# A change to a kernel

A Trainium2 kernel in raw Bass. Each change is traced through the code before it is run; then its result is given, and at the end why.

## The inputs

From the reference program:

~~~python
D_MODEL = 1024
BATCH = 1
SEQ = 512
DEPTH = 1
GRID_W = 64
NA_WIDTH = D_MODEL // 2
NA_HEADS = 8
NA_HEAD_DIM = NA_WIDTH // NA_HEADS
WIN_ROWS_MAX = 8
WIN_COLS = 16
POOL_WIDTH = D_MODEL - NA_WIDTH
POOL_WINDOWS = (2, 4, 8, 16)
POOL_GROUPS = len(POOL_WINDOWS)
POOL_GROUP_DIM = POOL_WIDTH // POOL_GROUPS
MIX_WIDTH = NA_WIDTH + POOL_WIDTH
IN_WIDTH = 3 * NA_WIDTH + POOL_WIDTH
D_FF = -(-8 * D_MODEL // (3 * 256)) * 256
EPS = 1e-6
HEAD_DIM = 64
N_HEADS = 8
N_KV_HEADS = 2
GROUP = N_HEADS // N_KV_HEADS
WINDOW = 128
BLOCK = 128
ATTN_SCALE = HEAD_DIM ** -0.5
ATTN_WIDTH = N_HEADS * HEAD_DIM
KV_WIDTH = N_KV_HEADS * HEAD_DIM
CONV_GROUPS = 8
CONV_WIDTH = CONV_GROUPS * 64
CONV_K = 3
IN_WIDTH_2 = ATTN_WIDTH + 2 * KV_WIDTH + 3 * CONV_WIDTH + 2 * D_MODEL
D_FF_2 = 2816
FFN_CONV_K = 3
NORM_EPS = 1e-5
_drawn_inputs = setup_inputs
def setup_inputs(seed=0):
    out = dict(first_inputs(seed))
    for name, value in second_inputs(seed + 1).items():
        if name != "x":
            out[name + "_2"] = value
    return out
def setup_inputs(seed=0):
    import zlib
    import numpy as np
    out = dict(_drawn_inputs(seed))
    spreads = {}
    factors = {'norm1_g': 3.579,
     'q_norm_g': 8.0,
     'k_norm_g': 8.0,
     'rpb': 5.164,
     'pool_scale': 4.05,
     'norm2_g': 3.542,
     'mix_norm_2': 3.828,
     'b_in_2': 3.375,
     'sinks_2': 64.0,
     'ffn_norm_2': 23.24,
     'final_norm_2': 7.721}
    for name, (base, spread) in spreads.items():
        noise = np.random.default_rng([zlib.crc32(name.encode()), seed]).standard_normal(out[name].shape)
        drawn = base * np.exp(spread * noise) if base else spread * noise
        out[name] = __import__('jax').numpy.asarray(drawn.astype(out[name].dtype))
    for name, factor in factors.items():
        out[name] = (out[name] * factor).astype(out[name].dtype)
    return out
~~~

## The kernel

This version passes the check below. Parts that the changes do not touch are left out, as marked.

~~~python
from contextlib import ExitStack
import concourse.bass as bass
from concourse import mybir
ALU = mybir.AluOpType
ACT = mybir.ActivationFunctionType
F32 = mybir.dt.float32
F32R = mybir.dt.float32r
AX_X = mybir.AxisListType.X
P = 128
MASKED = -1e30
def two_blocks(
    nc, x, norm1_g, w_in, q_norm_g, k_norm_g, rpb, w_pool, pool_scale, w_out, norm2_g, w_gate, w_up,
    w_down, mix_norm_2, w_in_2, b_in_2, sinks_2, conv_w_2, w_attn_branch_2, w_conv_branch_2,
    w_out_2, ffn_norm_2, w_up_2, ffn_conv_w_2, w_down_2, final_norm_2, out,
):
    T, D = x.shape[1], x.shape[2]
    KC = D // P
    NT = T // P
    F = w_gate.shape[2]
    FC = F // P
# ... lines 21 to 23 left out
    HEADS, HD = 8, 64
    GRID = 64
    ROWS = T // GRID
    RB, CB = rpb.shape[2], rpb.shape[3]
    UNITS = 16
    IN1 = 0
    OUT1 = IN1 + 2 * D // 256
# ... lines 31 to 37 left out
    with ExitStack() as ctx:
        def sb(name, shape, dt=F32):
            return ctx.enter_context(nc.sbuf_tensor(name, shape, dt))
        def sem(name):
            return ctx.enter_context(nc.semaphore(name))
        ps = ctx.enter_context(nc.psum_tensor("ps", [P, 8, 512], F32))
# ... lines 44 to 51 left out
        rs = sb("rs", [P, T])
        rms = sb("rms", [P, T])
        sq_sum = sb("sq_sum", [P, T])
        sq = sb("sq", [P, 2, T])
        ident = sb("ident", [P, P])
        ones = sb("ones", [P, P])
        head_ones = sb("head_ones", [P, P])
        eps = sb("eps", [P, 3])
        w_pool_sb = sb("w_pool_sb", [P, 4, P])
# ... lines 61 to 76 left out
        mid = sb("mid", [P, 14400])
# ... lines 78 to 100 left out
        def col(name, i=0):
            return vec[:, bass.ds(vec_of[name] + i, 1)]
        x_in = mid[:, 0:NT * D].rearrange("p (t d) -> p t d", t=NT)
        q1 = mid[:, 0:2048].rearrange("p (a t) -> p a t", a=4)
        k1 = mid[:, 2048:4096].rearrange("p (a t) -> p a t", a=4)
        v1 = mid[:, 4096:6144].rearrange("p (j c) -> p j c", j=4)
        bias = mid[:, 6144:10240]
        p1 = mid[:, 10240:11264].rearrange("p (b s) -> p b s", b=2)
        pt1 = mid[:, 11264:12288].rearrange("p (b s) -> p b s", b=2)
        PAD = 8
        U = T + 2 * PAD
        u_pad = mid[:, 12288:12288 + 2 * U].rearrange("p (b s) -> p b s", b=2)
        win = mid[:, 12288 + 2 * U:12288 + 4 * U].rearrange("p (b s) -> p b s", b=2)
# ... lines 114 to 121 stand in the diff
        v2_t = mid[:, 3584:4096]
        p2 = mid[:, 4096:5120].rearrange("p (b s) -> p b s", b=2)
        pt2 = mid[:, 5120:6144].rearrange("p (b s) -> p b s", b=2)
        cb = mid[:, 6144:8192].rearrange("p (a t) -> p a t", a=4)
        cc = mid[:, 8192:10240].rearrange("p (a t) -> p a t", a=4)
        CZ = T + 4
        cz = mid[:, 10240:10240 + 2 * CZ].rearrange("p (b s) -> p b s", b=2)
# ... lines 129 to 137 left out
        x_landed = [[sem(f"x_landed{t}{e}") for t in range(NT)] for e in range(2)]
# ... lines 139 to 145 left out
        bias_landed = sem("bias_landed")
        pool_w_landed = sem("pool_w_landed")
# ... lines 148 to 150 left out
        mm_done = sem("mm_done")
        evacuated = sem("evacuated")
        const_step = sem("const_step")
        bias_cleared = sem("bias_cleared")
        bias_ready = sem("bias_ready")
# ... lines 156 to 164 left out
        sum_cleared = sem("sum_cleared")
        sq_added = sem("sq_added")
# ... lines 167 to 170 left out
        qk_squared = sem("qk_squared")
        qk_summed = sem("qk_summed")
        qk_rooted = sem("qk_rooted")
        qk_inverted = sem("qk_inverted")
        qk_ready = sem("qk_ready")
        v_turned = sem("v_turned")
        v_ready = sem("v_ready")
# ... lines 178 to 188 left out
        heads_ready = sem("heads_ready")
# ... lines 190 to 194 left out
        pool_ready = sem("pool_ready")
# ... lines 196 to 228 left out
        def bank(n, m):
            return ps[:, (2 * (n % 2) if n >= 0 else 6) + m, :]
# ... lines 231 to 238 left out
        def squares_before(r):
            return NT + KC * (r - 1) if r else 0
        FIRST = HALF // 2
        SPAN = UNITS + 3
        def beside(first, count, units):
            steps = [(n, m, k) for n in range(first, first + count) for m in range(2)
# ... lines 245 to 258 stand in the diff
        CONV_PART = {IN2 + 3: (0, 0), IN2 + 4: (1, 0), IN2 + 5: (2, 0),
                     IN2 + 6: (1, 1), IN2 + 7: (2, 1), IN2 + 8: (0, 1)}
        def ends(part):
            return [u for u, steps in enumerate(BESIDE2) for n, m, k in steps
# ... lines 263 to 279 left out
        def inner(ap):
            return ap.rearrange("p (w x) -> p w x", x=GRID)[:, :, 8:56].rearrange("p w (b c) -> p b w c", c=16)
        def border(ap):
            return ap.rearrange("p (w e c) -> p w e c", e=8, c=8)[:, :, 0:8:7, :]
        def rows_up(ap, dim):
            dims = [list(d) for d in ap.ap]
            offset = ap.offset + (ROWS - 1) * dims[dim][0]
            dims[dim][0] = -dims[dim][0]
            return bass.AP(ap.tensor, offset, dims)
        def inner_q(ap):
            return rows_up(ap[:, P:T].rearrange("p (b c w) -> p b w c", b=3, c=16), 2)
        def border_q(ap):
            return rows_up(ap[:, 0:P].rearrange("p (e c w) -> p w e c", e=2, c=8), 1)
# ... lines 293 to 296 left out
        block = ctx.enter_context(nc.Block())
        @block.sync
        def _(sp):
            def load_x(e):
                c = slice(e * D // 2, (e + 1) * D // 2)
                for t in range(NT):
                    sp.dma_start(x_in[:, t, c], x[0, t * P:(t + 1) * P, c]).then_inc(x_landed[e][t], 16)
            def load(n, s, srcs, chunks=KC):
                for m, src in enumerate(srcs):
                    if not static(n) or n >= 2:
                        sp.wait_ge(w_lo_ready, 2 * n + m - 3)
                    sp.dma_start(
                        w_stage[:, s, m * HALF:(m + 1) * HALF].rearrange("p (k c) -> p k c", c=P)[:, 0:chunks, :],
                        src.rearrange("(k p) c -> p k c", p=P)).then_inc(w_landed[s][m], 16)
            def cols(w, c):
                return w[:, bass.ds(c, P)]
            def load_pairs(n0, panels, w, c0):
                with sp.Fori(0, panels // 2) as i:
                    for j in range(2):
                        c = c0 + i * 512 + j * 256
                        load(n0 + 2 * i + j, (n0 + j) % 2, [cols(w, c), cols(w, c + P)],
                             w.shape[0] // P)
# ... lines 319 to 325 left out
            def load_first(k0, signals):
                for m in range(2):
                    sp.dma_start(
                        w_stage[:, 0, m * HALF + k0 * P:m * HALF + k0 * P + FIRST].rearrange("p (k c) -> p k c", c=P),
                        cols(w_in[0][k0 * P:k0 * P + FIRST, :], m * P).rearrange("(k p) c -> p k c", p=P))\
                      .then_inc(signals[m], 16)
            load_x(0)
# ... lines 333 to 339 stand in the diff
                for e in range(2):
                    sp.dma_start(vec_rows[Q_ROW + i:Q_ROW + i + 1, 0, e * HD:(e + 1) * HD], g)\
# ... lines 342 to 358 stand in the diff
                load(IN2 + i, (IN2 + i) % 2, [cols(w_in_2[0], 256 * p), cols(w_in_2[0], 256 * p + P)])
            def load_branches(n, s, c):
                load(n, s, [cols(w_attn_branch_2[0], c), cols(w_conv_branch_2[0], c)], 4)
            def load_gates(n, s, c):
                load(n, s, [cols(w_in_2[0], c + 2304), cols(w_in_2[0], c + 2304 + D)])
# ... lines 364 to 369 left out
            sp.wait_ge(merged_ready, KC)
# ... lines 371 to 373 left out
            for t in range(NT):
                for half, done in enumerate((y_act, y_vec)):
                    sp.wait_ge(done, t + 1)
                    sp.dma_start(out[0, t * P:(t + 1) * P, y_half(half)], y_out[:, t, y_half(half)])\
                      .then_inc(out_landed, 16)
            sp.wait_ge(out_landed, 16 * 2 * NT)
        @block.gpsimd
        def _(pool):
            def select(ap, in_, base, pattern, mult, cmp=ALU.is_ge, fill=MASKED):
                return pool.affine_select(out=ap, in_=in_, compare_op=cmp, fill=fill, base=base,
                                          pattern=pattern, channel_multiplier=mult)
            def low_part(n, s):
                for m in range(2):
                    pool.wait_ge(w_hi_ready, 2 * n + m + 1)
                    c = slice(m * HALF, (m + 1) * HALF)
                    pool.tensor_tensor(w_lo[:, s, c], w_stage[:, s, c], low_of(w_hi[:, s, c]),
                                       ALU.subtract).then_inc(w_lo_ready, 1)
            pool.memset(ident[:, :], 0.0).then_inc(const_step, 1)
            pool.wait_ge(const_step, 1)
            select(ident[:, :], ident[:, :], 0, [[-1, P]], 1, ALU.not_equal, 1.0).then_inc(const_step, 1)
            pool.memset(eps[:, 0:1], 1e-6)
            pool.memset(eps[:, 1:2], 1e-5)
            pool.memset(ones[:, :], 1.0)
            pool.memset(head_ones[:, :], 0.0).then_inc(const_step, 1)
            pool.wait_ge(const_step, 3)
# ... lines 399 to 428 stand in the diff
                    pool.memset(inv_edge[:, g, 0, w:8], 0.5 / w)
                pool.memset(inv_edge[:, g, 1, 0:9 - w], 0.5 / w)
                for i in range(w):
# ... lines 432 to 435 left out
            pool.memset(mask2[:, 0, P:2 * P], 0.0)
            pool.memset(mask2[:, 1, :], 0.0).then_inc(edge_ready, 1)
            pool.wait_ge(edge_ready, 1)
# ... lines 439 to 444 stand in the diff
            low_part(PANELS - 1, (PANELS - 1) % 2)
        @block.scalar
        def _(act):
# ... lines 448 to 452 left out
            def high_part(n, s, m, read=None):
                act.wait_ge(w_landed[s][m], 8 * n - 8 * s + 16)
                if read is not None:
                    act.wait_ge(mm_done, 2 * read + m + 1)
                elif not static(n) or n >= 2:
                    act.wait_ge(mm_done, 2 * n + m - 3)
                c = slice(m * HALF, (m + 1) * HALF)
                act.activation(w_hi[:, s, c], w_stage[:, s, c], ACT.Copy).then_inc(w_hi_ready, 1)
            def ahead(n, s, blocks=(0, 1)):
                if not static(n) or n + 2 < PANELS:
                    for m in blocks:
                        high_part(n + 2, s, m)
            def norm_chunk(r, m, par, gain):
                act.activation(chunk(h_hi, m), chunk(xT, m), ACT.Copy, scale=col(gain, m)).then_inc(x_scaled, 1)
                if r or m >= 2:
                    wait_apart(sq_added, squares_before(r) + m - 1)
                act.activation(sq[:, par, :], chunk(xT, m), ACT.Square).then_inc(x_squared, 1)
            def norm_root(r):
                act.wait_ge(norm_summed, r + 1)
                e = 0 if r < 2 else 1
                act.activation(rms[:, :], ps[:, 4, :], ACT.Sqrt, scale=1.0 / D,
                               bias=eps[:, e:e + 1]).then_inc(norm_rooted, 1)
            act.wait_ge(const_step, 3)
            act.activation(eps[:, 2:3], eps[:, 0:1], ACT.Copy, scale=float(HD)).then_inc(eps_ready, 1)
# ... lines 477 to 481 left out
            for m in range(KC):
                act.wait_ge(x_ready, m + 1)
                act.activation(chunk(h_hi, m), chunk(xT, m), ACT.Copy, scale=col("norm1", m)).then_inc(x_scaled, 1)
# ... lines 485 to 489 left out
            high_part(1, 1, 1)
            for t in range(NT):
                for e in range(2):
# ... lines 493 to 524 stand in the diff
                    q = probs(p, u)[:, i * 256:(i + 1) * 256]
                    act.activation(q, q, ACT.Exp, scale=-1.0, bias=neg_max[:, u % 2, i:i + 1],
                                   accum_out=exp_sum[:, u % 2, i:i + 1]).then_inc(exp_done, 1)
            def copy_pt(u, pt):
                act.wait_ge(probs_turned, u + 1)
                if u >= 2:
                    act.wait_ge(pv_done, u - 1)
                act.activation(pt[:, u % 2, :], ps[:, 6, :], ACT.Copy).then_inc(pt_ready, 1)
# ... lines 533 to 538 stand in the diff
                    a = (u - 6) // 4
                    act.wait_ge(pv_done, 4 * a + 4)
                    act.activation(inner(chunk(g_hi, a)), inner_q(ps[:, 7, :]), ACT.Copy)
                    act.activation(border(chunk(g_hi, a)), border_q(ps[:, 7, :]), ACT.Copy).then_inc(heads_hi, 1)
                for n, m, k in BESIDE1[u]:
# ... lines 544 to 550 left out
            def update_norm(n0, r, gain):
                with act.Fori(0, 2) as i:
                    for j in range(2):
                        n = n0 + 2 * i + j
                        for e in range(2):
                            m = 4 * i + 2 * j + e
                            ahead(n, (n0 + j) % 2, [e])
                            wait_apart(evacuated, 2 * n + e + 1)
                            norm_chunk(r, m, e, gain)
            def ffn(base, r, second):
                done = FC if second else 0
                for gi, (n0, nd, f0, nf) in enumerate(ffn_plan(base)):
                    if gi == 0:
                        norm_root(r)
                    with act.Fori(0, nf // 2) as i:
                        for j in range(2):
# ... lines 567 to 571 left out
                            wait_apart(evacuated, 2 * n + 1)
                            if second:
                                c = f0 + j + 2 * i
                                act.activation(gate, f_in[:, j, 2:2 + T], ACT.Copy,
                                               scale=col("fconv2", c)).then_inc(f_tap_act, 1)
                                wait_apart(evacuated, 2 * n + 2)
                                act.activation(up, f_in[:, 2 + j, 2:2 + T], ACT.Copy,
                                               scale=col("fconv2", c + FC)).then_inc(f_tap_act, 1)
# ... lines 580 to 627 left out
            def gate_pair(m, behind=2):
                for e in range(2):
                    wait_apart(evacuated, 2 * MIX2 + 4 * m + behind + 1 + e)
                    act.activation(gates[:, e, :], gates[:, e, :], ACT.Sigmoid,
                                   bias=col("b_in", 18 + KC * e + m)).then_inc(gate_done, 1)
# ... lines 633 to 658 left out
            act.wait_ge(y_part[0], NT)
# ... lines 660 to 662 left out
            for t in range(NT):
# ... lines 664 to 666 left out
                act.activation(rms_col[:, t:t + 1], y_sq[:, 1, t:t + 1], ACT.Sqrt,
                               bias=y_bias[:, t:t + 1]).then_inc(y_rooted, 1)
# ... lines 669 to 673 left out
        def _(dve):
            def take_in(n, m, par, out):
                dve.wait_ge(mm_done, 2 * n + m + 1)
                dve.tensor_tensor(out, bank(par, m), rs[:, :], ALU.mult).then_inc(evacuated, 1)
            def add_squares(r, m, squares):
                dve.wait_ge(x_squared, squares_before(r) + m + 1)
                if not static(m) or m:
                    dve.wait_ge(sq_added, squares_before(r) + m)
                dve.wait_ge(sum_cleared, r)
                dve.tensor_tensor(sq_sum[:, :], sq_sum[:, :], squares, ALU.add).then_inc(sq_added, 1)
            def x_low(r, m, gain):
                dve.wait_ge(x_scaled, KC * r + m + 1)
                dve.scalar_tensor_tensor(chunk(h_lo, m), chunk(xT, m), col(gain, m),
                                         low_of(chunk(h_hi, m)), ALU.mult, ALU.subtract)\
                   .then_inc(h_ready, 1)
            def norm_low(r, m, par, gain):
                x_low(r, m, gain)
                add_squares(r, m, sq[:, par, :])
# ... lines 692 to 698 stand in the diff
            def x_take(m):
                dve.wait_ge(x_turned, m + 1)
                dve.tensor_copy(chunk(xT, m), ps[:, m % 4, :]).then_inc(x_ready, 1)
            def x_low_of_bank(m):
                dve.wait_ge(x_scaled, m + 1)
                dve.scalar_tensor_tensor(chunk(h_lo, m), ps[:, m % 4, :], col("norm1", m),
# ... lines 705 to 712 left out
            for t in range(NT):
                dve.wait_ge(x_squared, t + 1)
                dve.tensor_scalar(sq_sum[:, t * P:(t + 1) * P], ident[:, :], x_sq[:, t:t + 1], None,
                                  ALU.mult).then_inc(sq_added, 1)
            dve.wait_ge(vec_turned, 1)
            dve.tensor_copy(vec[:, KC:NV], ps[:, 5, KC:NV])
# ... lines 719 to 755 stand in the diff
                total = exp_sum[:, i, :]
                if u >= UNITS:
                    dve.wait_ge(sink_done, u - UNITS + 1)
                    dve.tensor_tensor(exp_all[:, i, :], total, exp_sink[:, i, :], ALU.add).then_inc(sum_ready, 1)
                    dve.wait_ge(sum_ready, u - UNITS + 1)
                    total = exp_all[:, i, :]
                dve.reciprocal(inv_sum[:, i, :], total).then_inc(inv_ready, 1)
                dve.wait_ge(inv_ready, u + 1)
                for b in range(2):
                    q = probs(p, u)[:, b * 256:(b + 1) * 256]
                    ins = dve.tensor_scalar(q, q, inv_sum[:, i, b:b + 1], None, ALU.mult)
                ins.then_inc(probs_ready, 1)
            def negated_scores(u, p, tables, factor, bound):
                for i, table in enumerate(tables):
                    c = slice(i * 256, (i + 1) * 256)
                    ins = dve.tensor_tensor_reduce(
# ... lines 772 to 787 stand in the diff
                if 0 in doublings:
                    n = IN1 + 6 + g // 2
                    if g >= 2:
                        dve.wait_ge(pool_mm, g - 1)
                    take_in(n, m, n, body)
                    dve.wait_ge(evacuated, 2 * n + m + 1)
# ... lines 794 to 800 left out
            def pool_means(g):
# ... lines 802 to 808 left out
                dve.tensor_tensor(edge[:, m, :, :], ends(sums), inv_edge[:, g, :, :], ALU.mult).then_inc(win_step, 1)
# ... lines 810 to 812 left out
                dve.scalar_tensor_tensor(body, sums, 0.5 / w, body, ALU.mult, ALU.subtract).then_inc(win_step, 1)
# ... lines 814 to 817 left out
            for u in range(SPAN + 1):
                if u < UNITS:
                    h, bs = unit1(u)
                    dve.wait_ge(scores_done, u + 1)
                    if u >= 4:
# ... lines 823 to 829 stand in the diff
                    dve.memset(u_pad[:, :, PAD + T:U], 0.0).then_inc(pads_cleared, 1)
                    dve.wait_ge(pads_cleared, 1)
                    dve.wait_ge(edge_ready, 1)
                if u >= 7 and u % 4 == 3:
                    a = (u - 7) // 4
                    dve.wait_ge(heads_hi, a + 1)
                    dve.tensor_tensor(inner(chunk(g_lo, a)), inner_q(ps[:, 7, :]),
                                      inner(low_of(chunk(g_hi, a))), ALU.subtract)
                    dve.tensor_tensor(border(chunk(g_lo, a)), border_q(ps[:, 7, :]),
# ... lines 839 to 844 stand in the diff
                    pool_sums(*SUMS_AT[u])
                if u - 1 in POOL_AT:
                    g = POOL_AT[u - 1]
                    dve.wait_ge(pool_hi, g + 1)
                    dve.scalar_tensor_tensor(chunk(g_lo, 4 + g), ps[:, g, :], col("pool", g),
                                             low_of(chunk(g_hi, 4 + g)), ALU.mult, ALU.subtract)\
                       .then_inc(pool_ready, 1)
            def update(n, e, par, m):
                dve.wait_ge(mm_done, 2 * n + e + 1)
                dve.tensor_tensor(chunk(xT, m), chunk(xT, m), bank(par, e), ALU.add).then_inc(evacuated, 1)
            def update_norm(n0, r, gain):
                with dve.Fori(0, 2) as i:
                    for j in range(2):
# ... lines 858 to 860 left out
                        for e in range(2):
                            dve.wait_ge(evacuated, 2 * n + e + 1)
# ... lines 863 to 1022 left out
        def _(pe):
            def step(par, blocks, k, operands, first, last, banks=None):
                for m in blocks:
                    x_hi, x_lo = operands(m, k)
                    w = slice(m * HALF + k * P, m * HALF + (k + 1) * P)
                    wh, wl = w_hi[:, par, w], w_lo[:, par, w]
                    for i, (a, b) in enumerate(((wh, x_hi), (wh, x_lo), (wl, x_hi))):
                        ins = pe.matmul(bank(par if banks is None else banks, m), a, b,
                                        start=first and i == 0, stop=last and i == 2)
                    if last:
                        ins.then_inc(mm_done, 1)
            def open_block(n, m):
                pe.wait_ge(w_lo_ready, 2 * n + m + 1)
                if not static(n) or n >= 2:
                    pe.wait_ge(evacuated, 2 * n + m - 3)
            def of(hi, lo):
                return lambda m, k: (hi[:, k * T:(k + 1) * T], lo[:, k * T:(k + 1) * T])
            H, G = of(h_hi, h_lo), of(g_hi, g_lo)
            def panel(n, par, operands, ready=None, base=0, order=range(KC)):
                order = list(order)
                for blocks in ([(0, 1)] if ready is not None else [(0,), (1,)]):
                    for m in blocks:
                        open_block(n, m)
                    for a, k in enumerate(order):
                        if ready is not None:
                            pe.wait_ge(ready, base + k + 1)
                        step(par % 2, blocks, k, operands, a == 0, a == len(order) - 1)
            def norm_sum(r):
                pe.wait_ge(sq_added, squares_before(r + 1))
                pe.matmul(ps[:, 4, :], ones[:, :], sq_sum[:, :], start=True, stop=True).then_inc(norm_summed, 1)
            pe.wait_ge(const_step, 2)
            pe.wait_ge(norm1_landed, 16)
            pe.transpose(ps[:, 5, 0:KC], vec_rows[0:KC, 0, :], ident[0:KC, 0:KC]).then_inc(norm1_turned, 1)
            def turn_x(m):
                if m >= 4:
                    pe.wait_ge(h_ready, m - 3)
                for t in range(NT):
                    if m % 4 == 0:
                        pe.wait_ge(x_landed[m // 4][t], 16)
                    ins = pe.transpose(ps[:, m % 4, t * P:(t + 1) * P], x_in[:, t, m * P:(m + 1) * P], ident[:, :])
# ... lines 1063 to 1083 stand in the diff
                for k in range(KC):
                    step(n % 2, [m], k, H, k == 0, k == KC - 1)
            for m in range(2):
                pe.wait_ge(first_lo, m + 1)
# ... lines 1088 to 1101 left out
            for tile, rows in enumerate(V_ROWS):
                ins = pe.transpose(ps[:, 5, at:at + rows], vec_rows[0:rows, tile, :], ident[0:rows, 0:rows])
                at += rows
            ins.then_inc(vec_turned, 1)
# ... lines 1106 to 1126 stand in the diff
                    pe.wait_ge(pt_ready, u)
                for j in range(4):
                    ins = pe.transpose(ps[:, 6, j * P:(j + 1) * P], probs(p, u)[:, j * P:(j + 1) * P], ident[:, :])
                ins.then_inc(probs_turned, 1)
            def score_pair(u, unit, queries, keys):
                for i in range(2):
                    for e in range(2):
# ... lines 1134 to 1136 left out
                        ins = pe.matmul(ps[:, 4 + e, i * 256:(i + 1) * 256], queries(r, h, b), keys(r, h, b),
                                        start=True, stop=True)
                        if i == 1:
                            ins.then_inc(scores_done, 1)
            def value_pair(u, unit, pt, value, keys):
                pe.wait_ge(pt_ready, u + 2)
                if u % 4 == 0 and u:
                    pe.wait_ge(heads_ready, u // 4)
                bs = unit(u % UNITS)[1]
                for i, b in enumerate(bs):
                    seen = [(s, j) for s, j in enumerate(keys(b)) if j >= 0]
                    for s, j in seen:
                        for e in range(2):
                            h = unit((u + e) % UNITS)[0]
                            ins = pe.matmul(ps[HD * e:HD * e + HD, 7, b * P:(b + 1) * P], value(h, j),
                                            pt[:, e, (2 * i + s) * P:(2 * i + s + 1) * P],
                                            start=(s, j) == seen[0], stop=(s, j) == seen[-1])
                            if (i, s) == (1, seen[-1][0]):
                                ins.then_inc(pv_done, 1)
# ... lines 1156 to 1164 stand in the diff
            def pool_matmul(u):
                if u in POOL_AT:
                    g = POOL_AT[u]
# ... lines 1168 to 1197 stand in the diff
                order = list(order or range(KC))
# ... lines 1199 to 1215 stand in the diff
                for gi, (n0, nd, f0, nf) in enumerate(ffn_plan(base)):
                    if gi == 0:
                        panel(n0, n0, H, h_ready, KC * r)
                        norm_sum(r)
                        panel(n0 + 1, n0 + 1, H)
                    panels(n0, nf // 2, H, first=0 if gi else 1)
# ... lines 1222 to 1236 left out
            for j in range(4):
                ins = pe.transpose(ps[:, 6, j * P:(j + 1) * P], v2_t[:, j * P:(j + 1) * P], ident[:, :])
            ins.then_inc(v_turned, 1)
# ... lines 1240 to 1288 left out
            NF = GROUPS[-1][1]
# ... lines 1290 to 1327 left out
~~~

## The check

Each version is built for the chip and then run in the instruction-level simulator with its race detector on. The run must end, and the outputs must be finite and agree with the reference within bounds. A version can fail by a data race, a semaphore race, a deadlock, NaN or inf, wrong values, a read of memory that it has not written, or a refusal by the build. The simulator fills memory that was never written with NaN and refuses most reads of bytes that still belong to an earlier tile.

## Change 1, to the kernel above

~~~diff
--- before.py
+++ after.py
@@ -114,8 +114,12 @@
         v_t = u_pad
         sq_start = mid[:, 6144:10240].rearrange("p (t d) -> p t d", t=NT)
         BR = 256
-        bias_in = mid[:, 4096:4096 + HEADS * BR].rearrange("p (h s) -> p h s", h=HEADS)
-        bias_in_edge = mid[:, 12288:12288 + HEADS * BR].rearrange("p (h s) -> p h s", h=HEADS)
+        BIAS_ROWS = [(c, 0, (ROWS - 1) * CB + 24) if c < 8 else (c, 8, (ROWS - 1) * CB + 23) for c in range(16)]
+        bias_in = mid[:, 10240:10240 + HEADS * BR].rearrange("p (h s) -> p h s", h=HEADS)
+        def qk_scratch(c):
+            return win[:, c % 2, 0:T]
+        def qk_root(c):
+            return (rms, sq_sum)[c % 2][:, :]
         q2 = mid[:, 0:2048].rearrange("p (a t) -> p a t", a=4)
         k2 = mid[:, 2048:3072].rearrange("p (a t) -> p a t", a=2)
         v2 = mid[:, 3072:3584].rearrange("p (n c) -> p n c", n=4)
@@ -245,14 +249,32 @@
                      for k in range(0, KC, 2)]
             cut = [len(steps) * u // units for u in range(units + 1)]
             return [steps[a:b] for a, b in zip(cut, cut[1:])] + [[] for _ in range(SPAN - units)]
-        steps1 = [s for steps in beside(IN1 + 6, 2, 1) for s in steps]
+        IN1_ORDER = (0, 2, 4, 1, 3, 5, 6, 7)
+        QK = [("q", 0), ("q", 1), ("k", 0), ("k", 1), ("q", 2), ("q", 3), ("k", 2), ("k", 3)]
+        QK_PANEL = (0, 0, 1, 1, 3, 3, 4, 4)
+        HALF_QK = len(QK) // 2
+        def qk_chunk(c):
+            name, i = QK[c]
+            return (q1 if name == "q" else k1)[:, i, :]
+        def qk_bank(c):
+            return 5 + c % 2 if c < HALF_QK else 2 * (QK_PANEL[c] % 2) + c % 2
+        steps1 = [s for steps in beside(IN1 + 4, 4, 1) for s in steps]
+        AHEAD1, steps1 = steps1[:3], steps1[3:]
         BESIDE1 = []
-        for count in (4, 1, 1, 2, 1, 1, 0, 2, 1, 0, 0, 3, 0, 0, 0, 0, 0, 0, 0):
+        for count in (3, 3, 3, 3, 3, 2, 2, 2, 2, 2, 2, 2, 0, 0, 0, 0, 0, 0, 0):
             BESIDE1.append(steps1[:count])
             steps1 = steps1[count:]
-        SUMS_AT = {0: (0, (0,)), 4: (1, (0,)), 5: (1, (1,)), 8: (2, (0,)), 9: (2, (1,)), 10: (2, (2,)),
+        assert not steps1
+        def v_bank(a):
+            return ps[:, 6 + a, :] if a < 2 else bank(5, a - 2)
+        QK_SUMS_AT = {0: (4, 5), 3: (6, 7)}
+        QK_ROOTS_AT = {1: (4, 5), 4: (6, 7)}
+        QK_NORM_AT = {1: 4, 2: 5, 4: 6, 5: 7}
+        K_TAKE_AT, K_SQUARES_AT, V_TAKE_AT, V_TURN_AT = 2, 3, 5, 6
+        SUMS_AT = {7: (0, (0,)), 8: (1, (0, 1)), 10: (2, (0,)), 11: (2, (1, 2)),
                    12: (3, (0,)), 13: (3, (1,)), 14: (3, (2,)), 15: (3, (3,))}
-        MEANS_AT, POOL_AT = {2: 0, 6: 1, 11: 2, 16: 3}, {4: 0, 8: 1, 13: 2, 18: 3}
+        MEANS_AT, POOL_AT = {8: 0, 9: 1, 12: 2, 16: 3}, {9: 0, 10: 1, 13: 2, 17: 3}
+        OUT1_AT = {12: 4, 13: 0, 14: 5, 15: 1, 16: 6, 17: 2}
         AFTER = 2
         BESIDE2 = beside(IN2 + 4, 5, SPAN) + [[] for _ in range(AFTER)]
         IN2_ORDER = (0, 1, 2, 3, 5, 7, 6, 8, 4)
@@ -333,7 +355,12 @@
             load_first(0, first_landed)
             load_x(1)
             load_first(KC // 2, w_landed[0])
-            load(IN1 + 1, 1, [cols(w_in[0], 256), cols(w_in[0], 256 + P)])
+            load(IN1 + 1, 1, [cols(w_in[0], IN1_ORDER[1] * 256), cols(w_in[0], IN1_ORDER[1] * 256 + P)])
+            sp.wait_ge(bias_cleared, 1)
+            for c, j, count in BIAS_ROWS:
+                sp.dma_start(bias_in[c * ROWS:(c + 1) * ROWS, :, j:j + count],
+                             bass.AP(rpb.tensor, rpb.offset + 7 - c + j,
+                                     [[CB, ROWS], [RB * CB, HEADS], [1, count]])).then_inc(bias_landed, 16)
             for tile, r, src in vec_loads[1:]:
                 sp.dma_start(vec_rows[r:r + src.shape[0], tile, :], src).then_inc(vec_landed, 16)
             for i, g in enumerate((q_norm_g, k_norm_g)):
@@ -342,17 +369,10 @@
                       .then_inc(vec_landed, 16)
             sp.dma_start(sink[:, :], bass.AP(sinks_2.tensor, sinks_2.offset, [[0, P], [1, HEADS]]))\
               .then_inc(vec_landed, 16)
-            for n in range(2, 4):
-                load(IN1 + n, n % 2, [cols(w_in[0], n * 256), cols(w_in[0], n * 256 + P)])
-            sp.wait_ge(bias_cleared, 1)
-            run = (ROWS - 1) * CB + 16
-            for c in range(16):
-                for dst, shift, first in ((bias_in, c, 7), (bias_in_edge, 0, 15 - c)):
-                    sp.dma_start(dst[c * ROWS:(c + 1) * ROWS, :, shift:shift + run],
-                                 bass.AP(rpb.tensor, rpb.offset + first,
-                                         [[CB, ROWS], [RB * CB, HEADS], [1, run]])).then_inc(bias_landed, 16)
-            sp.dma_start(w_pool_sb[:, :, :], w_pool[0].rearrange("g c d -> c g d")).then_inc(pool_w_landed, 16)
-            load_pairs(IN1 + 4, 4, w_in[0], 1024)
+            for n in range(2, 8):
+                load(IN1 + n, n % 2, [cols(w_in[0], IN1_ORDER[n] * 256), cols(w_in[0], IN1_ORDER[n] * 256 + P)])
+                if n == 3:
+                    sp.dma_start(w_pool_sb[:, :, :], w_pool[0].rearrange("g c d -> c g d")).then_inc(pool_w_landed, 16)
             load_pairs(OUT1, D // 256, w_out[0], 0)
             load_ffn(FFN1, w_gate[0], w_up[0], 0, w_down[0])
             for i, p in enumerate(IN2_ORDER):
@@ -399,30 +419,33 @@
             pool.memset(head_ones[0:HD, 0:HD], 1.0)
             pool.memset(head_ones[HD:P, HD:P], 1.0).then_inc(const_step, 1)
             pool.wait_ge(const_step, 4)
-            pool.memset(bias_in[:, :, :], 0.0)
-            pool.memset(bias_in_edge[:, :, :], 0.0).then_inc(bias_cleared, 1)
+            pool.memset(bias_in[:, :, :], 0.0).then_inc(bias_cleared, 1)
             for half, (signal, done) in enumerate(((first_hi, first_lo), (w_hi_ready, w_lo_ready))):
                 for m in range(2):
                     pool.wait_ge(signal, m + 1)
                     c = slice(m * HALF + half * FIRST, m * HALF + (half + 1) * FIRST)
                     pool.tensor_tensor(w_lo[:, 0, c], w_stage[:, 0, c], low_of(w_hi[:, 0, c]),
                                        ALU.subtract).then_inc(done, 1)
-            for n in range(1, 5):
-                low_part(n, n % 2)
-            pool.wait_ge(bias_landed, 16 * 2 * 16)
-            pool.wait_ge(sq_added, NT)
-            for h in range(HEADS):
+            def bias_tables(h):
                 rows = bias_in[:, h, 0:ROWS * CB].rearrange("p (w k) -> p w k", k=CB)
-                edges = bias_in_edge[:, h, 0:ROWS * CB].rearrange("p (w k) -> p w k", k=CB)[:, :, 0:16]
+                edges = bias_in[:, h, 8:8 + ROWS * CB].rearrange("p (w k) -> p w k", k=CB)[:, :, 0:16]
                 o = [bias[:, (4 * h + s) * P:(4 * h + s + 1) * P].rearrange("p (w k) -> p w k", k=16)
                      for s in range(4)]
                 select(o[0], rows[:, :, 0:16], ROWS - 1, [[0, ROWS], [ROWS, 16]], -1)
                 select(o[1][:, :, 0:15], rows[:, :, 16:31], -ROWS, [[0, ROWS], [-ROWS, 15]], 1)
                 pool.memset(o[1][:, :, 15:16], MASKED)
                 select(o[2], edges, P // 2 - 1, [[0, ROWS], [0, 16]], -1)
-                last = select(o[3], edges, -P // 2, [[0, ROWS], [0, 16]], 1)
-            last.then_inc(bias_ready, 1)
-            low_part(5, 1)
+                select(o[3], edges, -P // 2, [[0, ROWS], [0, 16]], 1).then_inc(bias_ready, 1)
+            low_part(1, 1)
+            low_part(2, 0)
+            pool.wait_ge(bias_landed, 16 * len(BIAS_ROWS))
+            pool.wait_ge(sq_added, NT)
+            for h in range(HEADS // 2):
+                bias_tables(h)
+            low_part(3, 1)
+            for h in range(HEADS // 2, HEADS):
+                bias_tables(h)
+            low_part(4, 0)
             for g in range(4):
                 w = 1 << g
                 if w < 8:
@@ -439,6 +462,7 @@
             select(mask2[:, 1, 0:P], mask2[:, 1, 0:P], -1, [[1, P]], -1)
             select(mask2[:, 1, P:2 * P], mask2[:, 1, P:2 * P], 0, [[-1, P]], 1)
             select(mask2[:, 0, P:2 * P], mask2[:, 0, P:2 * P], 0, [[-1, P]], 1).then_inc(mask_ready, 1)
+            low_part(5, 1)
             with pool.Fori(3, PANELS // 2) as i:
                 for j in range(2):
                     low_part(2 * i + j, j)
@@ -493,32 +517,34 @@
                     act.wait_ge(x_landed[e][t], 16)
                 act.activation(sq_start[:, t, :], x_in[:, t, :], ACT.Square,
                                accum_out=x_sq[:, t:t + 1]).then_inc(x_squared, 1)
-            def qk_squares(n):
-                for c in (2 * n, 2 * n + 1):
-                    act.wait_ge(evacuated, c + 1)
-                    if c >= 2:
-                        act.wait_ge(qk_summed, c - 1)
-                    act.activation(p1[:, c % 2, :], (q1 if c < 4 else k1)[:, c % 4, :],
-                                   ACT.Square).then_inc(qk_squared, 1)
+            def qk_squares(c):
+                act.wait_ge(evacuated, 2 * QK_PANEL[c] + c % 2 + 1)
+                if c >= 2:
+                    act.wait_ge(qk_summed, c - 1)
+                act.activation(qk_scratch(c), qk_chunk(c), ACT.Square).then_inc(qk_squared, 1)
             act.wait_ge(eps_ready, 1)
-            def qk_roots(n):
-                for c in (2 * n, 2 * n + 1):
-                    act.wait_ge(qk_summed, c + 1)
-                    if c >= 2:
-                        act.wait_ge(qk_ready, c - 1)
-                    act.activation(pt1[:, c % 2, :], ps[:, 5 + c % 2, :], ACT.Sqrt,
-                                   scale=1.0 if c < 4 else 1.0 / HD,
-                                   bias=eps[:, 2:3] if c < 4 else eps[:, 0:1]).then_inc(qk_rooted, 1)
+            def qk_roots(c):
+                act.wait_ge(qk_summed, c + 1)
+                if c >= 2:
+                    act.wait_ge(qk_ready, c - 1)
+                q = QK[c][0] == "q"
+                act.activation(qk_root(c), ps[:, qk_bank(c), :], ACT.Sqrt, scale=1.0 if q else 1.0 / HD,
+                               bias=eps[:, 2:3] if q else eps[:, 0:1]).then_inc(qk_rooted, 1)
             ahead(0, 0)
             norm_root(0)
-            qk_squares(0)
-            for n in range(1, 4):
-                ahead(n, n % 2)
-                qk_squares(n)
-                qk_roots(n - 1)
-            ahead(4, 0)
-            qk_roots(3)
-            ahead(5, 1)
+            ahead(1, 1)
+            for c in (0, 1):
+                qk_squares(c)
+            for c in (0, 1):
+                qk_roots(c)
+            for c in (2, 3):
+                qk_squares(c)
+            ahead(2, 0)
+            for c in (2, 3):
+                qk_roots(c)
+            ahead(3, 1)
+            for c in (4, 5):
+                qk_squares(c)
             def exps(u, p):
                 act.wait_ge(scores_read, u + 1)
                 for i in range(2):
@@ -533,6 +559,11 @@
             for u in range(SPAN):
                 if u < UNITS:
                     exps(u, p1)
+                for c in QK_ROOTS_AT.get(u, ()):
+                    qk_roots(c)
+                if u == K_SQUARES_AT:
+                    for c in (6, 7):
+                        qk_squares(c)
                 if 2 <= u < UNITS + 2:
                     copy_pt(u - 2, pt1)
                 if u >= 6 and u % 4 == 2:
@@ -692,7 +723,8 @@
             def norm_factor(r):
                 dve.wait_ge(norm_rooted, r + 1)
                 dve.reciprocal(rs[:, :], rms[:, :]).then_inc(rs_ready, 1)
-                dve.memset(sq_sum[:, :], 0.0).then_inc(sum_cleared, 1)
+                if r:
+                    dve.memset(sq_sum[:, :], 0.0).then_inc(sum_cleared, 1)
                 dve.wait_ge(rs_ready, r + 1)
             dve.wait_ge(norm1_turned, 1)
             dve.tensor_copy(vec[:, 0:KC], ps[:, 5, 0:KC]).then_inc(norm1_ready, 1)
@@ -719,37 +751,32 @@
             dve.tensor_scalar(neg_sink[:, :], sink[:, :], -1.0, None, ALU.mult).then_inc(vec_ready, 1)
             norm_factor(0)
             dve.wait_ge(vec_ready, 1)
-            def qk_take(n):
-                for m in range(2):
-                    c = 2 * n + m
-                    if c >= 4:
-                        take_in(n, m, n, k1[:, c - 4, :])
-                        continue
-                    dve.wait_ge(mm_done, c + 1)
-                    b = bank(n or -1, m)
-                    dve.tensor_tensor(inner_q(q1[:, c, :]), inner(b), inner(rs[:, :]), ALU.mult)
-                    dve.tensor_tensor(border_q(q1[:, c, :]), border(b), border(rs[:, :]),
-                                      ALU.mult).then_inc(evacuated, 1)
-            def qk_norm(n):
-                for c in (2 * n, 2 * n + 1):
-                    dve.wait_ge(qk_rooted, c + 1)
-                    dve.reciprocal(pt1[:, c % 2, :], pt1[:, c % 2, :]).then_inc(qk_inverted, 1)
-                    dve.wait_ge(qk_inverted, c + 1)
-                    x_ = (q1 if c < 4 else k1)[:, c % 4, :]
-                    dve.scalar_tensor_tensor(x_, x_, col("q" if c < 4 else "k"), pt1[:, c % 2, :],
-                                             ALU.mult, ALU.mult).then_inc(qk_ready, 1)
+            def q_take(c):
+                n = QK_PANEL[c]
+                dve.wait_ge(mm_done, 2 * n + c % 2 + 1)
+                b = bank(n or -1, c % 2)
+                dve.tensor_tensor(inner_q(qk_chunk(c)), inner(b), inner(rs[:, :]), ALU.mult)
+                dve.tensor_tensor(border_q(qk_chunk(c)), border(b), border(rs[:, :]),
+                                  ALU.mult).then_inc(evacuated, 1)
+            def k_take(c):
+                take_in(QK_PANEL[c], c % 2, QK_PANEL[c], qk_chunk(c))
+            def qk_norm(c):
+                dve.wait_ge(qk_rooted, c + 1)
+                dve.reciprocal(qk_root(c), qk_root(c)).then_inc(qk_inverted, 1)
+                dve.wait_ge(qk_inverted, c + 1)
+                dve.scalar_tensor_tensor(qk_chunk(c), qk_chunk(c), col(QK[c][0]), qk_root(c),
+                                         ALU.mult, ALU.mult).then_inc(qk_ready, 1)
             def v_take(n):
                 for m in range(2):
-                    a = 2 * (n - 4) + m
-                    if a >= 2:
-                        dve.wait_ge(v_turned, a - 1)
+                    if n == 5:
+                        dve.wait_ge(v_turned, m + 1)
                     dve.wait_ge(mm_done, 2 * n + m + 1)
                     dve.tensor_tensor(v_t[:, m, 0:T].rearrange("p (j w c) -> p j w c", j=4, c=16),
                                       by_chunk(bank(n, m)), by_chunk(rs[:, :]), ALU.mult).then_inc(evacuated, 1)
             def v_copy(a):
                 dve.wait_ge(v_turned, a + 1)
                 dve.tensor_copy(v1[:, :, a * P:(a + 1) * P],
-                                ps[:, 6 + a % 2, :].rearrange("p (j c) -> p j c", j=4)).then_inc(v_ready, 1)
+                                v_bank(a).rearrange("p (j c) -> p j c", j=4)).then_inc(v_ready, 1)
             def normalise(u, p):
                 i = u % 2
                 dve.wait_ge(exp_done, 2 * u + 2)
@@ -772,16 +799,20 @@
                         out=probs(p, u)[:, c], in0=ps[:, 4 + u % 2, c], in1=table, scale=-factor,
                         scalar=bound, op0=ALU.add, op1=ALU.min, accum_out=neg_max[:, u % 2, i:i + 1])
                 ins.then_inc(scores_read, 1)
-            qk_take(0)
-            for n in range(1, 4):
-                qk_take(n)
-                qk_norm(n - 1)
-            dve.wait_ge(bias_ready, 1)
-            v_take(4)
-            qk_norm(3)
-            v_copy(0)
-            v_copy(1)
-            v_take(5)
+            for c in (0, 1):
+                q_take(c)
+            for c in (2, 3):
+                k_take(c)
+            for c in (0, 1):
+                qk_norm(c)
+            v_take(2)
+            for c in (2, 3):
+                qk_norm(c)
+            for a in (0, 1):
+                v_copy(a)
+            for c in (4, 5):
+                q_take(c)
+            dve.wait_ge(bias_ready, HEADS)
             def pool_sums(g, doublings):
                 m = g % 2
                 body = u_pad[:, m, PAD:PAD + T]
@@ -823,7 +854,7 @@
                         dve.wait_ge(probs_turned, u - 3)
                     at = [bias[:, (2 * h + s) * 256:(2 * h + s + 1) * 256] for s in range(2)]
                     negated_scores(u, p1, [at[b == 0] for b in bs], 1.0, -4 * MASKED)
-                if u == 0:
+                if u == V_TURN_AT:
                     v_copy(2)
                     v_copy(3)
                     dve.memset(u_pad[:, :, 0:PAD], 0.0)
@@ -839,6 +870,15 @@
                                       border(low_of(chunk(g_hi, a))), ALU.subtract).then_inc(heads_ready, 1)
                 if 1 <= u <= UNITS:
                     normalise(u - 1, p1)
+                if u in QK_NORM_AT:
+                    qk_norm(QK_NORM_AT[u])
+                if u == K_TAKE_AT:
+                    for c in (6, 7):
+                        k_take(c)
+                if u == V_TAKE_AT:
+                    dve.wait_ge(qk_ready, len(QK))
+                    dve.memset(sq_sum[:, :], 0.0).then_inc(sum_cleared, 1)
+                    v_take(5)
                 if u in MEANS_AT:
                     pool_means(MEANS_AT[u])
                 if u in SUMS_AT:
@@ -1063,21 +1103,18 @@
                 ins.then_inc(x_turned, 1)
             for m in range(KC // 2):
                 turn_x(m)
-            def qk_sum(n):
-                for c in (2 * n, 2 * n + 1):
-                    pe.wait_ge(qk_squared, c + 1)
-                    if c >= 2:
-                        pe.wait_ge(qk_rooted, c - 1)
-                    pe.matmul(ps[:, 5 + c % 2, :], head_ones[:, :], p1[:, c % 2, :], start=True, stop=True)\
-                      .then_inc(qk_summed, 1)
+            def qk_sum(c):
+                pe.wait_ge(qk_squared, c + 1)
+                if c in (2, 3):
+                    pe.wait_ge(qk_rooted, c - 1)
+                pe.matmul(ps[:, qk_bank(c), :], head_ones[:, :], qk_scratch(c), start=True, stop=True)\
+                  .then_inc(qk_summed, 1)
             def turn_v(a):
-                pe.wait_ge(evacuated, 2 * (4 + a // 2) + a % 2 + 1)
+                pe.wait_ge(evacuated, 2 * (2 if a < 2 else 5) + a % 2 + 1)
                 if a == 0:
-                    pe.wait_ge(qk_rooted, 8)
-                if a >= 2:
-                    pe.wait_ge(v_ready, a - 1)
+                    pe.wait_ge(qk_rooted, HALF_QK)
                 for j in range(4):
-                    ins = pe.transpose(ps[:, 6 + a % 2, j * P:(j + 1) * P], v_t[:, a % 2, j * P:(j + 1) * P], ident[:, :])
+                    ins = pe.transpose(v_bank(a)[:, j * P:(j + 1) * P], v_t[:, a % 2, j * P:(j + 1) * P], ident[:, :])
                 ins.then_inc(v_turned, 1)
             def block(n, m):
                 open_block(n, m)
@@ -1106,21 +1143,20 @@
             norm_sum(0)
             block(1, 1)
             pe.wait_ge(const_step, 4)
-            panel(2, 2, H)
-            qk_sum(0)
-            for n in (3, 4):
-                block(n, 0)
-                qk_sum(n - 2)
-                block(n, 1)
             pe.wait_ge(vec_ready, 1)
-            qk_sum(3)
-            for m in range(2):
-                open_block(5, m)
-                for k in range(KC):
-                    step(1, [m], k, H, k == 0, k == KC - 1)
-                    if (m, k) == (1, 4):
-                        turn_v(0)
-                        turn_v(1)
+            block(2, 0)
+            for c in (0, 1):
+                qk_sum(c)
+            block(2, 1)
+            for c in (2, 3):
+                qk_sum(c)
+            block(3, 0)
+            open_block(3, 1)
+            for k in range(KC):
+                step(1, [1], k, H, k == 0, k == KC - 1)
+                if k == 4:
+                    turn_v(0)
+                    turn_v(1)
             def turn_probs(u, p):
                 pe.wait_ge(probs_ready, u + 1)
                 if u:
@@ -1156,9 +1192,25 @@
             def beside_unit(steps):
                 for n, m, k in steps:
                     if k == 0:
+                        if n in (5, 6):
+                            pe.wait_ge(qk_rooted, HALF_QK + 2 * (n - 5) + m + 1)
+                        if n == 7:
+                            pe.wait_ge(v_ready, 3 + m)
                         open_block(n, m)
                     for kk in (k, k + 1):
                         step(n % 2, [m], kk, H, kk == 0, kk == KC - 1)
+            def out1_beside(u):
+                if u in OUT1_AT:
+                    k = OUT1_AT[u]
+                    if k < 4:
+                        pe.wait_ge(heads_ready, k + 1)
+                    else:
+                        pe.wait_ge(pool_ready, k - 3)
+                    if u == min(OUT1_AT):
+                        pe.wait_ge(pool_ready, 2)
+                        for m in range(2):
+                            open_block(OUT1, m)
+                    step(0, (0, 1), k, G, u == min(OUT1_AT), False)
             def keys_of1(r, h, b):
                 keys = by_chunk(k1[r, h // 2, :])
                 return keys[:, b - 1:b + 1] if b else keys[:, 0:4:3]
@@ -1168,30 +1220,35 @@
                     pe.wait_ge(pool_in, g + 1)
                     pe.matmul(ps[:, g, :], w_pool_sb[:, g, :], u_pad[:, g % 2, PAD:PAD + T], start=True,
                               stop=True).then_inc(pool_mm, 1)
+            beside_unit(AHEAD1)
+            pe.wait_ge(qk_ready, HALF_QK)
+            pe.wait_ge(pool_w_landed, 16)
             for u in range(0, SPAN + 1, 2):
-                if u == 0:
-                    beside_unit(BESIDE1[u])
-                    pe.wait_ge(qk_ready, 8)
                 if u < UNITS:
                     if u:
                         pe.wait_ge(scores_read, u)
+                    if u == UNITS // 2:
+                        pe.wait_ge(qk_ready, len(QK))
                     score_pair(u, unit1, lambda r, h, b: q1[r, h // 2, b * P:(b + 1) * P], keys_of1)
-                if u:
-                    beside_unit(BESIDE1[u])
-                else:
+                beside_unit(BESIDE1[u] if u < SPAN else [])
+                for c in QK_SUMS_AT.get(u, ()):
+                    qk_sum(c)
+                if u == V_TURN_AT:
                     turn_v(2)
                     turn_v(3)
-                    pe.wait_ge(pool_w_landed, 16)
                 pool_matmul(u)
-                if u == 2:
-                    pe.wait_ge(v_ready, 4)
+                out1_beside(u)
                 if u >= 4:
+                    pe.wait_ge(v_ready, 2 if u - 4 < UNITS // 2 else 4)
                     value_pair(u - 4, unit1, pt1, lambda h, j: v1[:, j, h * HD:(h + 1) * HD], keys1)
                 if 2 <= u < UNITS + 2:
                     turn_probs(u - 2, p1)
                 if u + 1 < SPAN:
                     beside_unit(BESIDE1[u + 1])
+                    for c in QK_SUMS_AT.get(u + 1, ()):
+                        qk_sum(c)
                     pool_matmul(u + 1)
+                    out1_beside(u + 1)
                 if 2 <= u < UNITS + 2:
                     turn_probs(u - 1, p1)
             def panels(n0, pairs, operands, order=None, first=0):
@@ -1199,17 +1256,10 @@
                 with pe.Fori(first, pairs) as i:
                     for j in range(2):
                         panel(n0 + 2 * i + j, n0 + j, operands, order=order)
-            pe.wait_ge(pool_ready, 3)
-            for m in range(2):
-                open_block(OUT1, m)
-            for a, k in enumerate([4, 5, 6, 0, 1, 2, 7, 3]):
-                if k == 0:
-                    pe.wait_ge(heads_ready, 3)
-                if k == 7:
-                    pe.wait_ge(pool_ready, 4)
-                if k == 3:
-                    pe.wait_ge(heads_ready, 4)
-                step(0, (0, 1), k, G, a == 0, a == KC - 1)
+            pe.wait_ge(pool_ready, 4)
+            step(0, (0, 1), 7, G, False, False)
+            pe.wait_ge(heads_ready, 4)
+            step(0, (0, 1), 3, G, False, True)
             panel(OUT1 + 1, 1, G)
             panels(OUT1, 2, G, first=1)
             def ffn(base, r, done):
~~~

### Trace

1. Hunks in order.
- Layout: `bias_in` moves to mid 10240:12288 (aliases `p1`, `pt1`); `bias_in_edge` goes; `qk_scratch` is `win`, `qk_root` is `rms`/`sq_sum`.
- Schedule: panels become q01, k01, v01, q23, k23, v23, pool, pool; new `qk_bank`, `v_bank`, `BESIDE1`, `*_AT` tables.
- SP: 16 bias DMAs earlier; panel loads in `IN1_ORDER`.
- Pool: `bias_tables` per head, `bias_ready` counts to 8; `low_part(5)` later.
- ACT: per-chunk squares and roots, c=4..7 inside the unit loop.
- DVE: `sq_sum` memset moved; takes, norms, `v_take(5)`, `v_copy(2,3)` moved.
- PE: sums, `turn_v`, `out1_beside`, `qk_ready`/`v_ready` waits split.

2. Bias DMA bounds, taking rpb as 8×15×31 (derived from 8 rows, 16 columns; 465 per head). For c<8 the last index in a head is 7-c+7·31+240 = 464-c. For c≥8 it is 15-c+217+239 ≤ 463. Both fit. The destination ends at 241 or 248, under 256. `edges` reads up to 8+7·31+15 = 240; the memset covers the rest. Contents: `bias_in[x]` = rpb[7-c+x], as before. Edges need rpb[15-c+y] at x=8+y, which matches. For c≥8, `rows` columns 0..7 stay zero, and `o[0]` keeps 7-p+8k ≥ 0, so k ≥ c ≥ 8. For c<8, `o[1]` keeps p-8-8k ≥ 0, so k ≤ c-1 ≤ 6, column ≤ 217+22 = 239 < 241. Values hold.

3. Are `bias_in` and `bias` ordered? The memset precedes the DMAs by `bias_cleared`; Pool waits `bias_landed` 256, the full count of 16 DMAs. `bias` aliases `sq_start`, closed by `pool.wait_ge(sq_added, NT)`. `p1` is first written after `dve.wait_ge(bias_ready, HEADS)`; `pt1` by `copy_pt(0)`, downstream of `probs_ready`. The memset of `o[1][:, :, 15:16]` precedes the incrementing select on the same partitions.

4. Pool progress. `low_part(2)` needs ACT `ahead(0)` (`mm_done` 2, panel 0). `low_part(3)` needs `ahead(1)` (`mm_done` 4). `low_part(4)` needs `ahead(2,0)` (`mm_done` 6), placed after squares 2,3, which wait on `qk_summed` 2, issued after `block(2,0)`. All eight bias tables precede `low_part(4)`, so DVE's `bias_ready` wait needs only panel 3's high part. No cycle.

5. `evacuated` order on DVE: q_take 0,1 → 1,2; k_take 2,3 → 3,4; `v_take(2)` → 5,6; q_take 4,5 → 7,8; k_take 6,7 (u=2) → 9,10; `v_take(5)` (u=5) → 11,12; pool sums → 13 (u=7), 14 (u=8), 15 (u=10), 16 (u=12). These match 2n+m+1 for each panel.

6. `qk_root` reuse. `rms`: root 0 waits `qk_summed` 1 ← `qk_squared` 1 ← `evacuated` 1, and that take follows `dve.wait_ge(rs_ready, 1)`, so the reciprocal of `rms` is done. `sq_sum`: its reader `norm_sum(0)` finished before ACT's `norm_summed` wait. Root c≥2 waits `qk_ready` c-1. The memset at u=5 follows `dve.wait_ge(qk_ready, 8)`, and `add_squares` waits `sum_cleared` r; the count reaches 1 there.

7. Banks 5 and 6 early. Sum 0 writes bank 5 after `pe.wait_ge(vec_ready, 1)`, now moved ahead of it. Sum 1 writes bank 6, panel 0's bank `bank(-1,0)`; it needs `qk_squared` 2 ← `evacuated` 2. Sums 2,3 wait on roots. `turn_v(0)` waits `qk_rooted` 4. `score_pair(0)` writes banks 4,5 after `qk_ready` 4. `v_copy(0,1)` read banks 6,7; `turn_probs(0)` waits `probs_ready` 1, from later DVE work, and `value_pair(0)` waits `v_ready` 2.

8. `BESIDE1` by hand: 32 steps, 3 ahead, counts sum to 29. Cumulative ends: u0 6, u1 9, u2 12, u3 15, u4 18, u5 20, u6 22, u7 24, u8 26, u9 28, u10 30, u11 32. Blocks open at: (4,1) u0; (5,0) u1; (5,1) u3; (6,0) u4; (6,1) u6; (7,0) u8; (7,1) u10.
- Sums 4,5 write banks 2,3 after `evacuated` 7,8. Block (5,0) waits `qk_rooted` 5, from ACT at u=1, which needs `scores_read` 2 and `qk_summed` 5: `score_pair(0)`, which DVE's scores need, and sum 4 both come earlier on PE. (5,1) waits 6.
- Panel 4 ends in `BESIDE1[1]` (index 7 falls in 6..8). DVE's k_take at u=2 follows `normalise(1)` and scores 2; `score_pair(2)` needs only `scores_read` 2.
- Sums 6,7 (PE, u=3) write banks 0,1 and need ACT squares at u=3, after `exps(3)`. That needs DVE's scores 3, which need `scores_done` 4 from `score_pair(2)`. ACT's `copy_pt(0)` at u=2 needs `turn_probs(0)`, issued before the sums. Closed.
- (6,0) in PE u=4 waits `qk_rooted` 7: ACT u=4 roots follow `exps(4)` and `copy_pt(1)`, with `turn_probs(1)` at the end of PE u=2. Root 6 needs `qk_ready` 5 (DVE u=1), root 7 `qk_ready` 6 (DVE u=2). DVE scores 4 wait `probs_turned` 1. Satisfied.

9. The v23 path. `v_take(5)` at DVE u=5 needs `mm_done` 12 (index 15, `BESIDE1[4]`) and `qk_norm(7)` just before it. `normalise(4)` needs `exps(4)`. PE u=6: `score_pair(6)` waits `scores_read` 6; `BESIDE1[6]` opens (6,1) with `qk_rooted` 8 and `evacuated` 10. `turn_v(2,3)` wait `evacuated` 11,12 and write banks 2,3. DVE u=6 scores need `probs_turned` 3 (PE u=4), then `v_copy(2,3)`. The pad memsets follow: `v_t` spans 0:512 of each row, and `v_turned` 4 precedes them. Blocks (7,m) wait `v_ready` 3+m.

10. Is `win` free for pool sums at u=7? Its last readers are sums 6,7. DVE has waited `qk_rooted` 8, downstream of `qk_summed` 8. Body writes to `u_pad` follow `v_turned` 4.

11. Pool matmul banks. g=0 writes bank 0 in PE u=9 after `pool_in` 1, downstream of take 13. g=1 writes bank 1 at u=10 after means at DVE u=9, downstream of take 14. g=2 writes bank 2 at u=13 after take 15; g=3 writes bank 3 at u=17 after take 16. `pool_sums(2)` at DVE u=10 needs `pool_mm` 1 (PE u=9) and `mm_done` 15 (index 27, `BESIDE1[9]`); `score_pair(10)` follows both. `pool_sums(3)` at u=12 needs `pool_mm` 2 and `mm_done` 16. The bodies of `pool_sums`, `pool_means` and ACT's pool part are left out.

12. `out1_beside` into banks 0,1. At u=12 it waits `pool_ready` 2 (DVE u=11, before scores 12) and `evacuated` 13,14 (OUT1=8). At u=13, `heads_ready` 1 comes at DVE u=7. At u=15, `heads_ready` 2 comes at DVE u=11. At u=16, `pool_ready` 3 comes at DVE u=14. At u=17, `heads_ready` 3 comes at DVE u=15, via `heads_hi` at ACT u=14 needing `pv_done` 12 from `value_pair(10)` in PE u=14. Chunks 4,0,5,1,6,2,7,3 cover all eight, with `start` only on the first; nothing else writes banks 0,1 in between. The weights need ACT `ahead(6)`, whose lines after `for n, m, k in BESIDE1[u]` are left out; panel 4 no longer has an explicit `ahead(4, 0)`, and (4,0) ends at index 3, inside `BESIDE1[0]`, so both of its last steps lie in the lists ACT walks.

13. Head order: units below 8 are gated by `qk_ready` 4 and `v_ready` 2, units from 8 by 8 and 4. `unit1` is left out; the `u // 4` chunk index in `value_pair` and `a = (u - 6) // 4` agree with that split.

14. Weighing. No cycle, count mismatch or unordered access appears in the printed lines. The riskiest new access is the reuse of banks 2,3 by sums 4,5, panel 5, `turn_v(2,3)` and panel 7, closed by `pe.wait_ge(qk_rooted, HALF_QK + 2 * (n - 5) + m + 1)` and `pe.wait_ge(v_ready, 3 + m)`. The forecast is a pass, with a race as the residual risk.

Verdict before the run: it passes the check (chance of passing: 77 in 100).

### Result

The version passed the check. It also gave the right result on a Trainium2 chip.

## Why change 1 passed

A near version failed with a data race:

~~~text
RaceCondition: Single-core race (core 0)
WRITE(sq_sum) without proper synchronization with prior op READ(sq_sum) which is DVE instruction #95, but this WRITE is only synchronized with DVE instructions through #94.
[cut]
~~~

From that version to this one:

~~~diff
--- before.py
+++ after.py
@@ -877,4 +877,5 @@
                         k_take(c)
                 if u == V_TAKE_AT:
+                    dve.wait_ge(qk_ready, len(QK))
                     dve.memset(sq_sum[:, :], 0.0).then_inc(sum_cleared, 1)
                     v_take(5)
~~~

The change gives `sq_sum` a second use. `qk_root(c)` returns `(rms, sq_sum)[c % 2]`, so odd chunks keep their roots there. The clear that used to stand in `norm_factor(0)` now waits for the unit loop, at `u == V_TAKE_AT` (5). `QK_NORM_AT` puts `qk_norm(7)` at the same u, just ahead of it. Its last instruction, `dve.scalar_tensor_tensor(qk_chunk(c), qk_chunk(c), col(QK[c][0]), qk_root(c), ...)`, reads `sq_sum`, and the next DVE instruction is `dve.memset(sq_sum[:, :], 0.0)`.

The deciding rule comes from the message: a DVE write must be ordered by a wait or an explicit drain after an earlier read of the same bytes, even when that read is DVE's own. The near version's WRITE(sq_sum) was synchronized only through DVE #94, while the READ was #95. That fits `dve.wait_ge(qk_inverted, c + 1)` covering the reciprocal (likely #94) but not the multiply after it (likely #95).

`dve.wait_ge(qk_ready, len(QK))` closes the gap. `qk_ready` rises once per `qk_norm`, on that multiply, so the value 8 arrives only when the read for c=7 has completed. In the kernel before the change the memset's prior reader was PE's `norm_sum(0)`, ordered through `norm_summed` and `norm_rooted`.

The Trainium skill, "VectorE: DVE Perf Modes", reports stale same-engine read-after-write on trn2 and does not say this for write-after-read. Harm from the near version on a chip is not run.

The trace in hindsight. One line of step 1 is false in part: it puts ACT's c=4..7 inside the unit loop, but `for c in (4, 5): qk_squares(c)` stands before the loop, after `ahead(3, 1)`; only the roots 4..7 and the squares 6,7 are inside it. Step 6 decided it: "The memset at u=5 follows `dve.wait_ge(qk_ready, 8)`" is the line the near version lacked, though step 14 ranked banks 2,3 as the riskiest access instead. Step 2 took rpb as 8×15×31 without a printed shape. Steps 11, 12 and 13 rested on left-out lines: the bodies of `pool_sums` and `pool_means`, ACT's loop over `BESIDE1[u]` that must issue the weights' high parts, and `unit1`. The pass settles that those lines gave no deadlock, race or wrong head order, and that the bias DMAs stayed in bounds.

To carry over. When a change reuses a buffer as scratch and moves its clear, find the last reader before the clear and check that a wait that covers that read stands between them, also when both run on the same engine, where an explicit drain serves too.
